# A change to a kernel

A Trainium2 kernel in Tile. Each change is traced through the code before it is run; then its result is given, and at the end why.

## The inputs

From the reference program:

~~~python
D_MODEL = 1024
BATCH = 1
SEQ = 512
DEPTH = 2
GLA_HEADS = 4
GLA_DK = D_MODEL // (4 * GLA_HEADS)
GLA_DV = D_MODEL // (2 * GLA_HEADS)
GLA_GATE_RANK = 16
GLA_GATE_TEMP = 16.0
GLA_CHUNK = 64
MOBA_HEADS = 8
MOBA_DH = D_MODEL // (2 * MOBA_HEADS)
MOBA_BLOCK = 256
MOBA_TOPK = 3
MOBA_QCHUNK = 32
CONV_CH = D_MODEL // 2
CONV_K = 3
POOL_CH = D_MODEL // 2
POOL_WINDOWS = (2, 4, 8, 16)
POOL_GROUP = POOL_CH // len(POOL_WINDOWS)
D_FF = 4 * D_MODEL
EPS = 1e-6
GLA_QK = GLA_HEADS * GLA_DK
GLA_V = GLA_HEADS * GLA_DV
MOBA_W = MOBA_HEADS * MOBA_DH
EVEN_SPLITS = (GLA_QK, GLA_QK, GLA_V, GLA_V, GLA_GATE_RANK, MOBA_W, MOBA_W, MOBA_W)
EVEN_IN = sum(EVEN_SPLITS)
ODD_SPLITS = (CONV_CH, CONV_CH, CONV_CH, POOL_CH)
ODD_IN = sum(ODD_SPLITS)
N_EVEN = (DEPTH + 1) // 2
N_ODD = DEPTH // 2
kernel_name = "hybrid_gla_moba_conv_pool_trunk"
_drawn_inputs = setup_inputs
def setup_inputs(seed: int = 0) -> dict:
    key = jax.random.key(seed)
    ks = jax.random.split(key, 16)
    f32 = jnp.float32
    def nrm(k, shape, fan_in):
        return jax.random.normal(k, shape, f32) * (fan_in ** -0.5)
    def gain(k, shape):
        return 1.0 + 0.02 * jax.random.normal(k, shape, f32)
    return {
        "x": jax.random.normal(ks[0], (BATCH, SEQ, D_MODEL), f32),
        "norm_mix": gain(ks[1], (DEPTH, D_MODEL)),
        "norm_mlp": gain(ks[2], (DEPTH, D_MODEL)),
        "w_o": nrm(ks[3], (DEPTH, D_MODEL, D_MODEL), D_MODEL),
        "w1": nrm(ks[4], (DEPTH, D_MODEL, D_FF), D_MODEL),
        "w2": nrm(ks[5], (DEPTH, D_FF, D_MODEL), D_FF),
        "even_w_in": nrm(ks[6], (N_EVEN, D_MODEL, EVEN_IN), D_MODEL),
        "gla_w_gate2": nrm(ks[7], (N_EVEN, GLA_GATE_RANK, GLA_QK), GLA_GATE_RANK),
        "gla_b_gate": 0.1 * jax.random.normal(ks[8], (N_EVEN, GLA_QK), f32),
        "gla_out_norm": gain(ks[9], (N_EVEN, GLA_DV)),
        "moba_q_norm": gain(ks[10], (N_EVEN, MOBA_DH)),
        "moba_k_norm": gain(ks[11], (N_EVEN, MOBA_DH)),
        "odd_w_in": nrm(ks[12], (N_ODD, D_MODEL, ODD_IN), D_MODEL),
        "conv_w": nrm(ks[13], (N_ODD, CONV_K, CONV_CH), CONV_K),
        "pool_w": nrm(ks[14], (N_ODD, len(POOL_WINDOWS), POOL_GROUP, POOL_GROUP), POOL_GROUP),
        "pool_scale": gain(ks[15], (N_ODD, POOL_CH)),
    }
def setup_inputs(seed=0):
    import zlib
    import numpy as np
    out = dict(_drawn_inputs(seed))
    spreads = {}
    factors = {'gla_b_gate': 2.681,
     'gla_out_norm': 13.836,
     'moba_q_norm': 8.0,
     'moba_k_norm': 8.0,
     'pool_scale': 26.186,
     'norm_mlp': 4.692}
    for name, (base, spread) in spreads.items():
        noise = np.random.default_rng([zlib.crc32(name.encode()), seed]).standard_normal(out[name].shape)
        drawn = base * np.exp(spread * noise) if base else spread * noise
        out[name] = jnp.asarray(drawn.astype(out[name].dtype))
    for name, factor in factors.items():
        out[name] = (out[name] * factor).astype(out[name].dtype)
    return out
~~~

## The kernel

This version passes the check below. Parts that the changes do not touch are left out, as marked.

~~~python
from contextlib import ExitStack
import concourse.bass as bass
import concourse.tile as tile
from concourse import mybir
from concourse._compat import with_exitstack
F32 = mybir.dt.float32
F32R = mybir.dt.float32r
U32 = mybir.dt.uint32
AF = mybir.ActivationFunctionType
ALU = mybir.AluOpType
AX = mybir.AxisListType
P = 128
S = 512
# ... lines 14 to 19 stand in the diff
V_PSC = 33
V_CONV = 37
V_QN = 49
V_KN = 50
V_CQ = 51
V_CK = 55
V_N = 59
C_ID = 0
C_ONE = 128
C_DIST = 256
C_RST = 768
C_ICNT = 1280
C_MASK = 1344
C_N = 1472
@with_exitstack
def kernel_body(
    ctx: ExitStack,
    tc: tile.TileContext,
    xT: bass.AP,
    w: bass.AP,
    vec: bass.AP,
# ... lines 41 to 45 left out
):
    nc = tc.nc
    act, dve, pool, pe = nc.scalar, nc.vector, nc.gpsimd, nc.tensor
    cp = ctx.enter_context(tc.tile_pool(name="cp", bufs=1))
    wp = ctx.enter_context(tc.tile_pool(name="wp", bufs=4))
    np_ = ctx.enter_context(tc.tile_pool(name="np", bufs=2))
    ps = ctx.enter_context(
        tc.tile_pool(name="ps", bufs=2, space=bass.MemoryType.PSUM, reuse_waits="tile")
    )
    x = cp.tile([P, KT, S], F32, name="x")
    A = cp.tile([P, 32, S], F32R, name="A")
    cn = cp.tile([P, C_N], F32, name="cn")
    vc = cp.tile([P, V_N], F32, name="vc")
    g2 = cp.tile([33, 256], F32, name="g2")
    eps_c = cp.tile([P, 1], F32, name="eps_c")
    one_c = cp.tile([P, 1], F32, name="one_c")
    act.preload_act_table_set("natural_log_exp_and_others")
    dve.memset(eps_c, EPS)
    dve.memset(one_c, 1.0)
    ident = cn[:, C_ID : C_ID + P]
    ones = cn[:, C_ONE : C_ONE + P]
    dist = cn[:, C_DIST : C_DIST + S]
    rst = cn[:, C_RST : C_RST + S]
    icnt = cn[:, C_ICNT : C_ICNT + 64].rearrange("p (g t) -> p g t", g=4)
    gmask = cn[:, C_MASK : C_MASK + P]
    def col(i, n=1):
        return vc[:, i : i + n]
    def mm_tile(name):
        return ps.tile([P, 2, S], F32, tag="mm", name=name, bufs=2)
    def m_tile(name, tag="tp"):
# ... lines 76 to 84 stand in the diff
        hi = wp.tile([P, 1024], F32R, tag="whi", name=f"whi{i}")
        lo = wp.tile([P, 1024], F32R, tag="wlo", name=f"wlo{i}")
# ... lines 87 to 125 stand in the diff
        dve.scalar_tensor_tensor(t, y0, -0.5 / n, y0, op0=ALU.mult, op1=ALU.mult)
        dve.scalar_tensor_tensor(t, vp, n * EPS, t, op0=ALU.add, op1=ALU.mult)
# ... lines 128 to 144 stand in the diff
        pe.matmul(o, ones, ss, start=True, stop=True)
        y0 = np_.tile([P, S], F32, tag="nt", name=f"y0_{name}")
        t = np_.tile([P, S], F32, tag="nt", name=f"t_{name}")
        rs = np_.tile([P, S], F32, tag="rs", name=f"rs_{name}", bufs=1)
        gain_rsqrt(rs, o, 1024.0, y0, t)
        return rs
    def bc2(t):
        return t[:, None, :].to_broadcast([P, 2, S])
    def x_add(o, n):
        dve.tensor_add(x[:, 2 * n : 2 * n + 2, :], x[:, 2 * n : 2 * n + 2, :], o)
    class Norm:
        def __init__(self, name, gcol):
# ... lines 157 to 164 stand in the diff
        with ExitStack() as c2:
            mp = c2.enter_context(tc.tile_pool(name=f"mp{l}", bufs=2, reuse_waits="tile"))
            E = mp.tile([P, 16, S], F32R, tag="E", name=f"E{l}", bufs=1)
            st = {}
            def aslot(f):
                i = f % 8
                if (f // 8) % 2 == 0:
                    return A[:, 16 + i, :], A[:, 24 + i, :]
                return E[:, i, :], E[:, 8 + i, :]
            def apair(f):
                i = f % 8
                if (f // 8) % 2 == 0:
                    return A[:, 16 + i : 18 + i, :], A[:, 24 + i : 26 + i, :]
                return E[:, i : i + 2, :], E[:, 8 + i : 10 + i, :]
            def m1(g):
                for q in range(4):
                    f = 8 * g + 2 * q
                    o = t_unit(f"m1_{l}_{f}", H)
                    if "rs" not in st:
                        st["rs"] = nrm.rs()
                    r = mp.tile([P, 2, S], F32, tag="r", name=f"r_{l}_{f}")
                    dve.scalar_tensor_tensor(r, o, 0.0, bc2(st["rs"]), op0=ALU.max, op1=ALU.mult)
                    act.activation(r, r, AF.Square)
                    hi, lo = apair(f)
                    act.copy(hi, r)
                    dve.tensor_sub(lo, r, hi.bitcast(F32))
            def m2(g):
                for n in range(4):
                    o = mm_tile(f"m2_{l}_{g}_{n}")
                    for b in range(2):
                        hi, lo = wblock()
                        hi = hi.rearrange("p (k n) -> p k n", k=4)
                        lo = lo.rearrange("p (k n) -> p k n", k=4)
                        for kk in range(4):
                            k = 4 * b + kk
                            ah, al = aslot(8 * g + k)
                            for j in range(2):
                                c = slice(j * P, (j + 1) * P)
                                mm3(o[:, j, :], hi[:, kk, c], lo[:, kk, c], ah, al, k == 0, k == 7)
                    x_add(o, n)
                    if g == 3:
                        for k in (2 * n, 2 * n + 1):
                            if nxt is not None:
                                nxt.step(k)
                            else:
                                nc.sync.dma_start(out[k * P : (k + 1) * P, :], x[:, k, :])
            m1(0)
            m1(1)
            m2(0)
            m1(2)
            m2(1)
# ... lines 216 to 238 stand in the diff
        qg = tiny[:, 8:12]
# ... lines 240 to 309 stand in the diff
        dve.tensor_sub(wst[:, :, 16:32], wr, wst[:, :, 0:16].bitcast(F32))
        o = m_tile("glr", "av")
        for k in range(KT):
            pe.matmul(o, wst[:, k, :], A[:, k, :], start=k == 0, stop=False)
            pe.matmul(o, wst[:, k, :], A[:, 8 + k, :], start=False, stop=k == KT - 1)
# ... lines 315 to 356 stand in the diff
                          km[:, p, :], start=True, stop=True)
# ... lines 358 to 523 stand in the diff
            op = c2.enter_context(tc.tile_pool(name="op", bufs=1, reuse_waits="tile"))
            pw = op.tile([P, 4, P], F32, name="pw")
            pwh = op.tile([P, 4, P], F32R, name="pwh")
            pwl = op.tile([P, 4, P], F32R, name="pwl")
            nc.scalar.dma_start(pw, poolw)
            act.copy(pwh, pw)
            dve.tensor_sub(pwl, pw, pwh.bitcast(F32))
            rs = None
            for g2_ in range(2):
                o = t_unit(f"u{g2_}", H)
                if rs is None:
                    rs = nrm.rs()
                    rs2 = op.tile([P, S], F32, name="rs2")
                    dve.tensor_mul(rs2, rs, rs)
                for j in range(2):
                    g = 2 * g2_ + j
                    PAD = 16
                    u = op.tile([P, PAD + S], F32, tag="u", name=f"u_{g}", bufs=2)
                    pool.memset(u[:, 0:PAD], 0.0)
                    dve.tensor_mul(u[:, PAD:], o[:, j, :], rs)
# ... lines 544 to 561 left out
            for c in range(2):
                o = t_unit(f"cg{c}", H)
                cg = op.tile([P, 2, S], F32, tag="cg", name=f"cg_{c}", bufs=2)
                dve.tensor_mul(cg, o, bc2(rs2))
                o = t_unit(f"xc{c}", H)
                z = op.tile([P, 2, S + 2], F32, tag="z", name=f"z_{c}", bufs=2)
                pool.memset(z[:, :, 0:2], 0.0)
                dve.tensor_mul(z[:, :, 2:], cg, o)
                y = op.tile([P, 2, S], F32, tag="y", name=f"y_{c}", bufs=2)
                for j in range(2):
                    ch = 2 * c + j
                    cw = [col(V_CONV + 3 * ch + i) for i in range(3)]
                    act.activation(y[:, j, :], z[:, j, 2:], AF.Copy, scale=cw[2])
                    dve.scalar_tensor_tensor(y[:, j, :], z[:, j, 1 : S + 1], cw[1], y[:, j, :], op0=ALU.mult,
                                             op1=ALU.add)
                    dve.scalar_tensor_tensor(y[:, j, :], z[:, j, 0:S], cw[0], y[:, j, :], op0=ALU.mult, op1=ALU.add)
                pool.tensor_mul(y, y, bc2(rs))
                o = t_unit(f"bg{c}", H)
                dve.tensor_mul(y, y, o)
                act.copy(A[:, 16 + 2 * c : 18 + 2 * c, :], y)
                dve.tensor_sub(A[:, 24 + 2 * c : 26 + 2 * c, :], y, A[:, 16 + 2 * c : 18 + 2 * c, :].bitcast(F32))
            for n in range(4):
# ... lines 584 to 591 stand in the diff
    odd_mixer(n2, n3)
    mlp(1, n3, None)
def _t_block(np, w, k0, n0, width):
    per = 1024 // width
    return w[k0 : k0 + per * P, n0 : n0 + width].reshape(per, P, width).transpose(1, 0, 2).reshape(P, 1024)
def _pair(np, blocks, w, ks, n0):
    for k0 in ks:
        blocks.append(_t_block(np, w, k0, n0, 256))
def _layout(np, i):
    x = i["x"]
    we, wodd = i["even_w_in"][0], i["odd_w_in"][0]
    w_o, w1, w2 = i["w_o"], i["w1"], i["w2"]
    qa, ka, va, ra, glr, qb, kb, vb = 0, 256, 512, 1024, 1536, 1552, 2064, 2576
    blocks = []
    def tok(n0):
        for b in range(4):
            blocks.append(_t_block(np, we, 256 * b, n0, 512))
    def mlp(l):
        def m1(g):
            for q in range(4):
                _pair(np, blocks, w1[l], (0, 512), (8 * g + 2 * q) * P)
        def m2(g):
            for n in range(4):
# ... lines 615 to 625 stand in the diff
        _pair(np, blocks, w_o[0], (0,), 256 * n)
    mlp(0)
    bg, cg, xc, u = 0, 512, 1024, 1536
    for r in range(2):
        _pair(np, blocks, wodd, (0, 512), u + 256 * r)
    for c in range(2):
        for b in (cg, xc, bg):
            _pair(np, blocks, wodd, (0, 512), b + 256 * c)
    for n in range(4):
        _pair(np, blocks, w_o[1], (512, 0), 256 * n)
    mlp(1)
    w = np.stack(blocks)
    h = np.arange(8)
    cq = np.repeat(-np.exp2(h - 2.0), 64).reshape(4, P).T
    ck = np.repeat(-np.exp2(2.0 - h) / 256.0, 64).reshape(4, P).T
    vec = np.concatenate(
        [
# ... lines 643 to 647 left out
            np.tile(i["moba_q_norm"].T, (2, 1)),
            np.tile(i["moba_k_norm"].T, (2, 1)),
# ... lines 650 to 652 left out
        axis=1,
# ... lines 654 to 656 left out
    dist = np.where(m - 384 > p, BIG, p - (m - 384))
# ... lines 658 to 660 left out
    con = np.concatenate(
        [
# ... lines 663 to 665 left out
            np.tile(np.where(np.arange(S) % 64 == 0, 0.0, 1.0), (P, 1)),
            np.tile(icnt, (P, 1)),
            mask,
        ],
        axis=1,
# ... lines 671 to 702 left out
~~~

## The check

Each version is built for the chip and then run in the instruction-level simulator with its race detector on. The run must end, and the outputs must be finite and agree with the reference within bounds. A version can fail by a data race, a semaphore race, a deadlock, NaN or inf, wrong values, a read of memory that it has not written, or a refusal by the build. The simulator fills memory that was never written with NaN and refuses most reads of bytes that still belong to an earlier tile. Tile gives a tile its slot at its first write; tiles of one tag take their slots in the order in which the code first writes them, while other ready work may be reordered; a deadlock over slots is found when the kernel is built.

## Change 1, to the kernel above

~~~diff
--- before.py
+++ after.py
@@ -14,6 +14,8 @@
 KT = 8
 EPS = 1e-6
 BIG = 1e30
+ATT_F = (0.7, 1.0, 1.0, 1.0, 0.7, 1.0)
+GLA_F = (0.8, 0.8, 0.8, 0.8)
 V_MIX = 0
 V_MLP = 16
 V_GLAN = 32
@@ -76,9 +78,8 @@
         return ps.tile([P, S], F32, tag=tag, name=name, bufs=2 if tag == "s" else 1)
     wcount = [0]
     ready = []
-    def wblock():
-        if ready:
-            return ready.pop(0)
+    AHEAD = 2
+    def emit_block():
         i = wcount[0]
         wcount[0] += 1
         raw = wp.tile([P, 1024], F32, tag="raw", name=f"raw{i}", bufs=2)
@@ -87,39 +88,67 @@
         nc.sync.dma_start(raw, w[i])
         act.copy(hi, raw)
         dve.tensor_sub(lo, raw, hi.bitcast(F32))
-        return hi, lo
+        ready.append((hi, lo))
+    def wblock():
+        while len(ready) < AHEAD + 1 and wcount[0] < w.shape[0]:
+            emit_block()
+        return ready.pop(0)
     def mm3(o, w_hi, w_lo, a_hi, a_lo, start, stop, swap=False):
         if swap:
             w_hi, w_lo, a_hi, a_lo = a_hi, a_lo, w_hi, w_lo
         pe.matmul(o, w_hi, a_hi, start=start, stop=False)
         pe.matmul(o, w_hi, a_lo, start=False, stop=False)
         pe.matmul(o, w_lo, a_hi, start=False, stop=stop)
-    def t_unit(name, acts, width=2):
+    def t_unit_g(name, acts):
         o = mm_tile(name)
         n = len(acts)
-        per = 1024 // (width * P)
-        for b in range(n // per):
+        for b in range(n // 4):
             hi, lo = wblock()
-            hi = hi.rearrange("p (k n) -> p k n", k=per)
-            lo = lo.rearrange("p (k n) -> p k n", k=per)
-            for kk in range(per):
-                k = b * per + kk
-                for j in range(width):
+            hi = hi.rearrange("p (k n) -> p k n", k=4)
+            lo = lo.rearrange("p (k n) -> p k n", k=4)
+            for kk in range(4):
+                k = b * 4 + kk
+                for j in range(2):
                     c = slice(j * P, (j + 1) * P)
                     mm3(o[:, j, :], hi[:, kk, c], lo[:, kk, c], A[:, acts[k][0], :], A[:, acts[k][1], :],
                         k == 0, k == n - 1)
+                if k < n - 1:
+                    yield
         return o
-    def tok_blocks():
-        return [wblock() for _ in range(4)]
-    def tok_unit(name, blocks, half):
-        o = mm_tile(name)
-        for k in range(KT):
-            hi, lo = blocks[k // 2]
-            c = slice((k % 2) * S, (k % 2 + 1) * S)
-            for j in range(2):
-                t = slice((2 * half + j) * P, (2 * half + j + 1) * P)
-                mm3(o[:, j, :], hi[:, c], lo[:, c], A[:, k, t], A[:, 8 + k, t], k == 0, k == KT - 1, swap=True)
-        return o
+    def drain(g):
+        while True:
+            try:
+                next(g)
+            except StopIteration as e:
+                return e.value
+    def t_unit(name, acts):
+        return drain(t_unit_g(name, acts))
+    def tok_g(name, evac):
+        blocks = []
+        for half in range(2):
+            o = mm_tile(f"{name}{half}")
+            for k in range(KT):
+                if half == 0 and k % 2 == 0:
+                    blocks.append(wblock())
+                hi, lo = blocks[k // 2]
+                c = slice((k % 2) * S, (k % 2 + 1) * S)
+                for j in range(2):
+                    t = slice((2 * half + j) * P, (2 * half + j + 1) * P)
+                    mm3(o[:, j, :], hi[:, c], lo[:, c], A[:, k, t], A[:, 8 + k, t], k == 0, k == KT - 1, swap=True)
+                if k == KT - 1:
+                    evac(half, o)
+                yield
+    class Pump:
+        def __init__(self, gen):
+            self.gen, self.acc = gen, 0.0
+        def __call__(self, n=1.0):
+            self.acc += n
+            while self.acc >= 1.0:
+                self.acc -= 1.0
+                next(self.gen, None)
+        def rest(self):
+            for _ in self.gen:
+                pass
     def gain_rsqrt(out_, vp, n, y0, t):
         act.activation(y0, vp, AF.Ln, scale=1.0 / n, bias=eps_c)
         act.activation(y0, y0, AF.Exp, scale=-0.5)
@@ -128,17 +157,17 @@
         dve.scalar_tensor_tensor(out_, t, 1.5, y0, op0=ALU.add, op1=ALU.mult)
     H = [(k, 8 + k) for k in range(KT)]
     O = [(16 + k, 24 + k) for k in range(KT)]
-    def split_h(k, gcol):
-        act.activation(A[:, k, :], x[:, k, :], AF.Copy, scale=col(gcol + k))
+    def split_h(k, gcol, src):
+        act.activation(A[:, k, :], src[:, k, :], AF.Copy, scale=col(gcol + k))
         dve.scalar_tensor_tensor(
-            A[:, 8 + k, :], x[:, k, :], col(gcol + k), A[:, k, :].bitcast(F32), op0=ALU.mult, op1=ALU.subtract
+            A[:, 8 + k, :], src[:, k, :], col(gcol + k), A[:, k, :].bitcast(F32), op0=ALU.mult, op1=ALU.subtract
         )
-    def sumsq(ss, k, name):
+    def sumsq(ss, k, name, src):
         if k == 0:
-            act.activation(ss, x[:, k, :], AF.Square)
+            act.activation(ss, src[:, k, :], AF.Square)
             return
         sq = np_.tile([P, S], F32, tag="nt", name=f"sq_{name}{k}")
-        act.activation(sq, x[:, k, :], AF.Square)
+        act.activation(sq, src[:, k, :], AF.Square)
         pool.tensor_add(ss, ss, sq)
     def norm_rs(ss, name):
         o = m_tile(f"nps_{name}")
@@ -157,8 +186,8 @@
             self.name, self.gcol = name, gcol
             self.ss = np_.tile([P, S], F32, tag="ss", name=f"ss_{name}", bufs=1)
         def step(self, k):
-            split_h(k, self.gcol)
-            sumsq(self.ss, k, self.name)
+            split_h(k, self.gcol, x)
+            sumsq(self.ss, k, self.name, x)
         def rs(self):
             return norm_rs(self.ss, self.name)
     def mlp(l, nrm, nxt):
@@ -216,23 +245,26 @@
             m1(3)
             m2(2)
             m2(3)
-    nc.sync.dma_start(vc, vec)
-    nrm = Norm("n0", V_MIX)
-    first = []
-    for k in range(KT):
-        nc.sync.dma_start(x[:, k, :], xT[:, k, :])
-        split_h(k, V_MIX)
-        if k % 2 == 0:
-            first.append(wblock())
-    ready.extend(first)
-    nc.sync.dma_start(cn, con)
-    nc.sync.dma_start(g2, wg2)
     def even_mixer(nrm, nxt):
         ops = ExitStack()
         kp = ops.enter_context(tc.tile_pool(name="kp", bufs=1, reuse_waits="tile"))
         gp = ops.enter_context(tc.tile_pool(name="gp", bufs=1, reuse_waits="tile"))
         ms = ExitStack()
         mp = ms.enter_context(tc.tile_pool(name="mb", bufs=2, reuse_waits="tile"))
+        order = ExitStack()
+        order.enter_context(tc.manual_schedule(engines={mybir.EngineType.PE}))
+        xin = kp.tile([P, KT, S], F32, name="xin")
+        for k in range(KT):
+            nc.sync.dma_start(xin[:, k, :], xT[:, k, :])
+            split_h(k, V_MIX, xin)
+            if k % 2 == 0:
+                emit_block()
+        nc.sync.dma_start(cn, con)
+        nc.sync.dma_start(g2, wg2)
+        wr = gp.tile([P, KT, 16], F32, name="wr")
+        nc.sync.dma_start(wr, wglr)
+        for k in range(KT):
+            sumsq(nrm.ss, k, "n0", xin)
         tiny = kp.tile([P, 64], F32, name="tiny")
         rs_t = tiny[:, 0:4]
         rs2_t = tiny[:, 4:8]
@@ -240,70 +272,85 @@
         pen = tiny[:, 16:32].rearrange("p (t h) -> p t h", t=2)
         for p in range(4):
             dve.tensor_mul(qg[:, p : p + 1], col(V_QN), col(V_CQ + p))
-        va = x[:, 0:4, :]
-        q1 = x[:, 4:6, :]
-        kc = x[:, 6, :].rearrange("p (a s t) -> p a s t", a=2, s=4)
-        rs = None
-        kT = kp.tile([P, 4, S], F32, name="kT", tag="kT", bufs=1)
-        qT = kp.tile([P, 4, S], F32, name="qT", tag="qT", bufs=1)
+        va = xin[:, 0:4, :]
+        q1 = xin[:, 4:6, :]
+        kc = xin[:, 6, :].rearrange("p (a s t) -> p a s t", a=2, s=4)
+        ra = xin[:, 7, :]
+        kT = x[:, 0:4, :]
+        qT = x[:, 4:8, :]
         vb = [A[:, i : i + 2, :].rearrange("p a (h d) -> p (a h) d", d=P) for i in (16, 18, 24, 26)]
-        for which, dst in (("k", kT), ("q", qT)):
-            blocks = tok_blocks()
-            for half in range(2):
-                o = tok_unit(f"{which}b{half}", blocks, half)
-                if rs is None:
-                    for k in range(KT):
-                        sumsq(nrm.ss, k, "n0")
-                    rs = nrm.rs()
-                    rp = m_tile("rs_tp")
-                    for t in range(4):
-                        pe.matmul(rp[:, 2 * t : 2 * t + 2], rs[:, t * P : (t + 1) * P], ident[:, 0:2], start=True,
-                                  stop=True)
-                    dve.tensor_copy(rs_t, rp[:, 0:8].rearrange("p (t two) -> p t two", two=2)[:, :, 0])
-                    dve.tensor_mul(rs2_t, rs_t, rs_t)
-                nm = f"{which}{half}"
-                sm = kp.tile([P, 4, 16], F32, tag="sm", name=f"sm_{nm}", bufs=2)
-                v, y0, tt, f = (sm[:, i, :].rearrange("p (t h) -> p t h", t=2) for i in range(4))
-                for j in range(2):
-                    sq = mp.tile([P, S], F32, tag="pt", name=f"sq_{nm}{j}", bufs=5)
-                    act.activation(sq, o[:, j, :], AF.Square)
-                    dve.tensor_reduce(v[:, j, :], sq.rearrange("p (h d) -> p h d", d=64), axis=AX.X, op=ALU.add)
-                hh = slice(2 * half, 2 * half + 2)
-                dve.tensor_mul(v, v, rs2_t[:, hh, None].to_broadcast([P, 2, 8]))
-                gain_rsqrt(f, v, 64.0, y0, tt)
-                dve.tensor_mul(f, f, rs_t[:, hh, None].to_broadcast([P, 2, 8]))
-                kns = []
-                for j in range(2):
-                    kn = mp.tile([P, S], F32, tag="pt", name=f"kn_{nm}{j}", bufs=5)
-                    dve.tensor_mul(
-                        kn.rearrange("p (h d) -> p h d", d=64),
-                        o[:, j, :].rearrange("p (h d) -> p h d", d=64),
-                        f[:, j, :, None].to_broadcast([P, 8, 64]),
-                    )
-                    kns.append(kn)
-                for p2 in range(2):
-                    tp = m_tile(f"tp_{nm}{p2}", "s")
-                    for pi in range(2):
-                        p = 2 * p2 + pi
-                        for j in range(2):
-                            pe.transpose(tp[:, (2 * pi + j) * P : (2 * pi + j + 1) * P],
-                                         kns[j][:, p * P : (p + 1) * P], ident)
-                    for pi in range(2):
-                        p = 2 * p2 + pi
-                        act.activation(dst[:, p, 2 * half * P : (2 * half + 2) * P],
-                                       tp[:, pi * 256 : (pi + 1) * 256], AF.Copy,
-                                       scale=col(V_KN) if which == "k" else qg[:, p : p + 1])
-        blocks = tok_blocks()
-        for half in range(2):
-            o = tok_unit(f"vb{half}", blocks, half)
+        G = gp.tile([P, 2, S], F32, name="G")
+        B = gp.tile([P, 2, S], F32, name="B")
+        eb = gp.tile([P, 2, S], F32, name="eb")
+        dec = gp.tile([P, 2, 4, 2], F32, name="dec")
+        dec2 = gp.tile([P, 2, 4], F32, name="dec2")
+        blast = gp.tile([P, 16], F32, name="blast")
+        sl = gp.tile([P, 4, S], F32, name="sl")
+        held = {}
+        def hold(which):
+            def f(half, o):
+                held[which, half] = o
+            return f
+        def qk_norm(which, half):
+            o = held[which, half]
+            nm = f"{which}{half}"
+            sm = kp.tile([P, 4, 16], F32, tag="sm", name=f"sm_{nm}", bufs=2)
+            v, y0, tt, f = (sm[:, i, :].rearrange("p (t h) -> p t h", t=2) for i in range(4))
+            for j in range(2):
+                sq = mp.tile([P, S], F32, tag="pt", name=f"sq_{nm}{j}", bufs=5)
+                act.activation(sq, o[:, j, :], AF.Square)
+                dve.tensor_reduce(v[:, j, :], sq.rearrange("p (h d) -> p h d", d=64), axis=AX.X, op=ALU.add)
+            hh = slice(2 * half, 2 * half + 2)
+            dve.tensor_mul(v, v, rs2_t[:, hh, None].to_broadcast([P, 2, 8]))
+            gain_rsqrt(f, v, 64.0, y0, tt)
+            dve.tensor_mul(f, f, rs_t[:, hh, None].to_broadcast([P, 2, 8]))
+            kns = []
+            for j in range(2):
+                kn = mp.tile([P, S], F32, tag="pt", name=f"kn_{nm}{j}", bufs=5)
+                dve.tensor_mul(
+                    kn.rearrange("p (h d) -> p h d", d=64),
+                    o[:, j, :].rearrange("p (h d) -> p h d", d=64),
+                    f[:, j, :, None].to_broadcast([P, 8, 64]),
+                )
+                kns.append(kn)
+            held[which, half] = kns
+        def qk_turn(which, half):
+            kns = held[which, half]
+            dst = kT if which == "k" else qT
+            for p2 in range(2):
+                tp = m_tile(f"tp_{which}{half}{p2}", "s")
+                for pi in range(2):
+                    p = 2 * p2 + pi
+                    for j in range(2):
+                        pe.transpose(tp[:, (2 * pi + j) * P : (2 * pi + j + 1) * P], kns[j][:, p * P : (p + 1) * P],
+                                     ident)
+                for pi in range(2):
+                    p = 2 * p2 + pi
+                    act.activation(dst[:, p, 2 * half * P : (2 * half + 2) * P], tp[:, pi * 256 : (pi + 1) * 256],
+                                   AF.Copy, scale=col(V_KN) if which == "k" else qg[:, p : p + 1])
+        def vb_evac(half, o):
             for j in range(2):
                 t = 2 * half + j
                 o8 = o[:, j, :].rearrange("p (h d) -> p h d", d=64)
                 act.activation(vb[t][:, :, 0:64], o8, AF.Copy, scale=rs_t[:, t : t + 1])
                 dve.scalar_tensor_tensor(vb[t][:, :, 64:128], o8, rs_t[:, t : t + 1],
                                          vb[t][:, :, 0:64].bitcast(F32), op0=ALU.mult, op1=ALU.subtract)
-        wr = gp.tile([P, KT, 16], F32, name="wr")
-        nc.sync.dma_start(wr, wglr)
+        def proj():
+            yield from tok_g("kb", hold("k"))
+            yield from tok_g("qb", hold("q"))
+            yield from tok_g("vb", vb_evac)
+        pj = Pump(proj())
+        pj(10)
+        rs = nrm.rs()
+        pj(4)
+        rp = m_tile("rs_tp")
+        for t in range(4):
+            pe.transpose(rp[:, t * P : (t + 1) * P], rs[:, t * P : (t + 1) * P], ident)
+        dve.tensor_copy(rs_t, rp.rearrange("p (t c) -> p t c", c=P)[:, :, 0])
+        dve.tensor_mul(rs2_t, rs_t, rs_t)
+        qk_norm("k", 0)
+        pj(2)
+        qk_norm("k", 1)
         wst = wp.tile([P, 1024], F32R, tag="whi", name="wst").rearrange("p (k n) -> p k n", k=KT)
         pool.memset(wst.bitcast(F32), 0.0)
         act.copy(wst[:, :, 0:16], wr)
@@ -315,42 +362,48 @@
         glr = np_.tile([33, S], F32, tag="nt", name="glr")
         dve.memset(glr, 1.0)
         dve.tensor_mul(glr[0:32, :], o[0:32, :], rs[0:32, :])
-        z = mm_tile("z")
+        pj(1)
+        qk_turn("k", 0)
+        pj(4)
+        qk_turn("k", 1)
+        pj(3)
+        qk_norm("q", 0)
         for p in range(2):
-            pe.matmul(z[:, p, :], g2[:, p * P : (p + 1) * P], glr, start=True, stop=True)
-        G = gp.tile([P, 2, S], F32, name="G")
-        B = gp.tile([P, 2, S], F32, name="B")
-        eb = gp.tile([P, 2, S], F32, name="eb")
-        act.activation(G, z, AF.Abs)
-        act.activation(G, G, AF.Exp, scale=-1.0)
-        act.activation(G, G, AF.Ln, bias=one_c)
-        dve.scalar_tensor_tensor(G, z, 0.0, G, op0=ALU.min, op1=ALU.subtract)
-        for p in range(2):
+            z = m_tile(f"z{p}", "s")
+            pe.matmul(z, g2[:, p * P : (p + 1) * P], glr, start=True, stop=True)
+            act.activation(G[:, p, :], z, AF.Abs)
+            act.activation(G[:, p, :], G[:, p, :], AF.Exp, scale=-1.0)
+            act.activation(G[:, p, :], G[:, p, :], AF.Ln, bias=one_c)
+            dve.scalar_tensor_tensor(G[:, p, :], z, 0.0, G[:, p, :], op0=ALU.min, op1=ALU.subtract)
             dve.tensor_tensor_scan(B[:, p, :], rst, G[:, p, :], 0.0, op0=ALU.mult, op1=ALU.add)
         act.activation(eb, B, AF.Exp, scale=1.0 / 16.0)
         act.activation(G, B, AF.Exp, scale=-1.0 / 16.0)
         b4 = B.rearrange("p a (c t) -> p (a c) t", t=64)
         eb4 = eb.rearrange("p a (c t) -> p (a c) t", t=64)
-        dec = gp.tile([P, 2, 4, 2], F32, name="dec")
-        dec2 = gp.tile([P, 2, 4], F32, name="dec2")
         dve.tensor_copy(dec.rearrange("p a s c -> p (a s c)"), eb4[:, :, 63])
         dve.tensor_mul(dec2, dec[:, :, :, 0], dec[:, :, :, 1])
-        blast = gp.tile([P, 16], F32, name="blast")
         dve.tensor_copy(blast, b4[:, :, 63])
         pool.tensor_sub(b4, blast[:, :, None].to_broadcast([P, 16, 64]), b4)
         act.activation(B, B, AF.Exp, scale=1.0 / 16.0)
         pool.tensor_mul(eb, eb, bc2(rs))
         pool.tensor_mul(G, G, bc2(rs))
         pool.tensor_mul(B, B, bc2(rs))
+        pj(5)
+        qk_turn("q", 0)
+        pj(3)
+        qk_norm("q", 1)
+        pj(5)
+        qk_turn("q", 1)
         km = kp.tile([P, 4, 2], F32, name="km", tag="km", bufs=1)
         dve.memset(km, 0.0)
-        gps = m_tile("gate", "av")
         for p in range(4):
             ks = kp.tile([P, 1], F32, tag="ksum", name=f"ks{p}", bufs=2)
             dve.tensor_reduce(ks, kT[:, p, 0:256], axis=AX.X, op=ALU.add)
             for h in range(2):
                 r = slice(64 * h, 64 * h + 64)
                 dve.tensor_mul(km[r, p, h : h + 1], ks[r], vc[r, V_CK + p : V_CK + p + 1])
+        pj(4)
+        gps = m_tile("gate", "av")
         for t in range(2):
             for p in range(4):
                 pe.matmul(gps[:, t * 8 + 2 * p : t * 8 + 2 * p + 2], qT[:, p, (2 + t) * P : (3 + t) * P],
@@ -358,166 +411,227 @@
         dve.tensor_scalar(pen, gps[:, 0:16].rearrange("p (t h) -> p t h", t=2), 0.0, 0.0, op0=ALU.mult,
                           op1=ALU.is_equal)
         dve.tensor_scalar(pen, pen, -BIG, BIG, op0=ALU.mult, op1=ALU.add)
-        for p in range(4):
-            of = mp.tile([P, S], F32, tag="of", name=f"of{p}")
-            for hh in range(2):
-                h = 2 * p + hh
-                slope = 2.0 ** -(h + 1)
-                r = slice(64 * hh, 64 * hh + 64)
-                av = m_tile(f"av{h}", "av")
-                for g in range(2):
-                    pts = []
-                    for ii in range(2):
-                        i = 2 * g + ii
-                        n = (i + 1) * P
-                        nm = f"{h}_{i}"
-                        s_ = m_tile(f"s_{nm}", "s")
-                        pe.matmul(s_[:, :n], qT[r, p, i * P : (i + 1) * P], kT[r, p, :n], start=True, stop=True)
-                        pt = mp.tile([P, S], F32, tag="pt", name=f"p_{nm}", bufs=5)
-                        ac = mp.tile([P, 4], F32, tag="ac", name=f"ac_{nm}", bufs=6)
-                        d0 = dist[:, 384 - P * i : 512]
-                        if i < 2:
-                            dve.tensor_tensor_reduce(pt[:, :n], d0, s_[:, :n], slope, 3e38, op0=ALU.add,
-                                                     op1=ALU.min, accum_out=ac[:, 1:2])
-                        else:
-                            dp = mp.tile([P, 256], F32, tag="dp", name=f"dp_{nm}")
-                            pool.tensor_scalar(dp, d0[:, :256], pen[:, i - 2, h : h + 1], None, op0=ALU.add)
-                            dve.tensor_tensor_reduce(pt[:, 256:n], d0[:, 256:n], s_[:, 256:n], slope, 3e38,
-                                                     op0=ALU.add, op1=ALU.min, accum_out=ac[:, 0:1])
-                            dve.tensor_tensor_reduce(pt[:, :256], dp, s_[:, :256], slope, ac[:, 0:1], op0=ALU.add,
-                                                     op1=ALU.min, accum_out=ac[:, 1:2])
-                        act.activation(pt[:, :n], pt[:, :n], AF.Exp, scale=-1.0, bias=ac[:, 1:2],
-                                       accum_out=ac[:, 2:3])
-                        dve.reciprocal(ac[:, 3:4], ac[:, 2:3])
-                        dve.tensor_scalar(pt[:, :n], pt[:, :n], ac[:, 3:4], None, op0=ALU.mult)
-                        pts.append(pt)
-                    for jj in range(g + 1):
-                        tp = m_tile(f"ptp_{h}_{g}{jj}")
-                        w_ = 512 if jj < g else 384
-                        c = 0
-                        spans = []
-                        for j in (2 * jj, 2 * jj + 1):
-                            c0 = c
-                            for ii in range(2):
-                                if 2 * g + ii >= j:
-                                    pe.transpose(tp[:, c : c + P], pts[ii][:, j * P : (j + 1) * P], ident)
-                                    c += P
-                            spans.append((j, c0, c))
-                        th = mp.tile([P, 2, S], F32R, tag="th", name=f"th_{h}_{g}{jj}", bufs=3)
-                        act.copy(th[:, 0, :w_], tp[:, :w_])
-                        dve.tensor_sub(th[:, 1, :w_], tp[:, :w_], th[:, 0, :w_].bitcast(F32))
-                        for j, c0, c1 in spans:
-                            q0 = (2 * g + 2) * P - (c1 - c0)
-                            for u in range(2):
-                                pe.matmul(av[:, q0 : (2 * g + 2) * P], vb[j][:, h, :], th[:, u, c0:c1],
-                                          start=j == 0 and u == 0, stop=j == 2 * g + 1 and u == 1)
-                lo_ = mp.tile([64, S], F32, tag="lo", name=f"lo{h}", bufs=1)
-                act.copy(lo_, av[64:128, :])
-                dve.tensor_add(of[r, :], av[0:64, :], lo_)
-            act.copy(A[:, 16 + 4 + p, :], of)
-            dve.tensor_sub(A[:, 24 + 4 + p, :], of, A[:, 16 + 4 + p, :].bitcast(F32))
-        ms.close()
-        sl = gp.tile([P, 4, S], F32, name="sl")
-        def silu(r2, o):
+        def c4(t):
+            return t.rearrange("p a (s c t) -> p a s c t", c=2, t=64)
+        q2, k1, k2 = eb, G, B
+        def va_evac(half, o):
             for j in range(2):
-                ra = x[:, 7, :]
+                t = 2 * half + j
+                act.activation(va[:, t, :], o[:, j, :], AF.Copy, scale=rs_t[:, t : t + 1])
+        def ra_g(r2):
+            o = yield from t_unit_g(f"ra{r2}", H)
+            for j in range(2):
                 s1 = sl[:, 2 * r2 + j, :]
                 dve.tensor_mul(ra, o[:, j, :], rs)
                 act.activation(s1, ra, AF.Exp, scale=-1.0)
                 act.activation(s1, s1, AF.Ln, bias=one_c)
                 act.activation(s1, s1, AF.Exp, scale=-1.0)
                 pool.tensor_mul(s1, s1, ra)
-        silu(0, t_unit("ra0", H))
-        def c4(t):
-            return t.rearrange("p a (s c t) -> p a s c t", c=2, t=64)
-        q = t_unit("qa", H)
-        q2 = eb
-        dve.scalar_tensor_tensor(q1, q, 0.125, eb, op0=ALU.mult, op1=ALU.mult)
-        for p in range(2):
-            pool.tensor_copy(c4(q2)[:, p, :, 0, :], c4(q1)[:, p, :, 0, :])
-            pool.tensor_mul(c4(q2)[:, p, :, 1, :], c4(q1)[:, p, :, 1, :],
-                            dec[:, p, :, 0, None].to_broadcast([P, 4, 64]))
-        kk_ = t_unit("ka", H)
-        k1, k2 = G, B
-        dve.tensor_mul(k1, kk_, G)
-        dve.tensor_mul(k2, kk_, B)
-        for p in range(2):
-            pool.tensor_copy(kc[:, p], c4(k2)[:, p, :, 0, :])
-            pool.tensor_mul(c4(k2)[:, p, :, 0, :], kc[:, p], dec[:, p, :, 1, None].to_broadcast([P, 4, 64]))
-        silu(1, t_unit("ra1", H))
-        blocks = tok_blocks()
-        for half in range(2):
-            o = tok_unit(f"va{half}", blocks, half)
-            for j in range(2):
-                t = 2 * half + j
-                act.activation(va[:, t, :], o[:, j, :], AF.Copy, scale=rs_t[:, t : t + 1])
+            yield
+        def fill():
+            q = yield from t_unit_g("qa", H)
+            dve.scalar_tensor_tensor(q1, q, 0.125, eb, op0=ALU.mult, op1=ALU.mult)
+            for p in range(2):
+                pool.tensor_copy(c4(q2)[:, p, :, 0, :], c4(q1)[:, p, :, 0, :])
+                pool.tensor_mul(c4(q2)[:, p, :, 1, :], c4(q1)[:, p, :, 1, :],
+                                dec[:, p, :, 0, None].to_broadcast([P, 4, 64]))
+            yield
+            kk_ = yield from t_unit_g("ka", H)
+            dve.tensor_mul(k1, kk_, G)
+            dve.tensor_mul(k2, kk_, B)
+            for p in range(2):
+                pool.tensor_copy(kc[:, p], c4(k2)[:, p, :, 0, :])
+                pool.tensor_mul(c4(k2)[:, p, :, 0, :], kc[:, p], dec[:, p, :, 1, None].to_broadcast([P, 4, 64]))
+            yield
+            yield from ra_g(0)
+            yield from tok_g("va", va_evac)
+            yield from ra_g(1)
+            for n in range(4):
+                o = yield from t_unit_g(f"wob{n}", O[4:8])
+                x_add(o, n)
+                yield
+        f = Pump(fill())
+        hs = {}
+        def s_step(h, g):
+            p, hh = divmod(h, 2)
+            slope = 2.0 ** -(h + 1)
+            r = slice(64 * hh, 64 * hh + 64)
+            for i in (2 * g, 2 * g + 1):
+                n = (i + 1) * P
+                nm = f"{h}_{i}"
+                s_ = m_tile(f"s_{nm}", "s")
+                pe.matmul(s_[:, :n], qT[r, p, i * P : (i + 1) * P], kT[r, p, :n], start=True, stop=True)
+                pt = mp.tile([P, S], F32, tag="pt", name=f"p_{nm}", bufs=5)
+                ac = mp.tile([P, 4], F32, tag="ac", name=f"ac_{nm}", bufs=6)
+                d0 = dist[:, 384 - P * i : 512]
+                if i < 2:
+                    dve.tensor_tensor_reduce(pt[:, :n], d0, s_[:, :n], slope, 3e38, op0=ALU.add, op1=ALU.min,
+                                             accum_out=ac[:, 1:2])
+                else:
+                    dp = mp.tile([P, 256], F32, tag="dp", name=f"dp_{nm}")
+                    pool.tensor_scalar(dp, d0[:, :256], pen[:, i - 2, h : h + 1], None, op0=ALU.add)
+                    dve.tensor_tensor_reduce(pt[:, 256:n], d0[:, 256:n], s_[:, 256:n], slope, 3e38, op0=ALU.add,
+                                             op1=ALU.min, accum_out=ac[:, 0:1])
+                    dve.tensor_tensor_reduce(pt[:, :256], dp, s_[:, :256], slope, ac[:, 0:1], op0=ALU.add,
+                                             op1=ALU.min, accum_out=ac[:, 1:2])
+                act.activation(pt[:, :n], pt[:, :n], AF.Exp, scale=-1.0, bias=ac[:, 1:2], accum_out=ac[:, 2:3])
+                dve.reciprocal(ac[:, 3:4], ac[:, 2:3])
+                dve.tensor_scalar(pt[:, :n], pt[:, :n], ac[:, 3:4], None, op0=ALU.mult)
+                hs[h, i] = pt
+        def t_step(h, g, jj):
+            tp = m_tile(f"ptp_{h}_{g}{jj}")
+            w_ = 512 if jj < g else 384
+            c = 0
+            spans = []
+            for j in (2 * jj, 2 * jj + 1):
+                c0 = c
+                for i in (2 * g, 2 * g + 1):
+                    if i >= j:
+                        pe.transpose(tp[:, c : c + P], hs[h, i][:, j * P : (j + 1) * P], ident)
+                        c += P
+                spans.append((j, c0, c))
+            th = mp.tile([P, 2, S], F32R, tag="th", name=f"th_{h}_{g}{jj}", bufs=3)
+            act.copy(th[:, 0, :w_], tp[:, :w_])
+            dve.tensor_sub(th[:, 1, :w_], tp[:, :w_], th[:, 0, :w_].bitcast(F32))
+            hs[h, g, jj] = th, spans
+        def a_step(h, g, jj):
+            p, hh = divmod(h, 2)
+            if g == 0:
+                hs["av"] = m_tile(f"av{h}", "av")
+                if hh == 0:
+                    hs["of"] = mp.tile([P, S], F32, tag="of", name=f"of{p}")
+            av = hs["av"]
+            th, spans = hs[h, g, jj]
+            for j, c0, c1 in spans:
+                q0 = (2 * g + 2) * P - (c1 - c0)
+                for u in range(2):
+                    pe.matmul(av[:, q0 : (2 * g + 2) * P], vb[j][:, h, :], th[:, u, c0:c1], start=j == 0 and u == 0,
+                              stop=j == 2 * g + 1 and u == 1)
+            if g == 1 and jj == 1:
+                r = slice(64 * hh, 64 * hh + 64)
+                of = hs["of"]
+                lo_ = mp.tile([64, S], F32, tag="lo", name=f"lo{h}", bufs=1)
+                act.copy(lo_, av[64:128, :])
+                dve.tensor_add(of[r, :], av[0:64, :], lo_)
+                if hh == 1:
+                    act.copy(A[:, 16 + 4 + p, :], of)
+                    dve.tensor_sub(A[:, 24 + 4 + p, :], of, A[:, 16 + 4 + p, :].bitcast(F32))
+        pj(1)
+        s_step(0, 0)
+        pj(2)
+        s_step(0, 1)
+        pj.rest()
+        for h in range(8):
+            last = h == 7
+            f(ATT_F[0])
+            t_step(h, 0, 0)
+            f(ATT_F[1])
+            if not last:
+                s_step(h + 1, 0)
+            a_step(h, 0, 0)
+            f(ATT_F[2])
+            t_step(h, 1, 0)
+            f(ATT_F[3])
+            if not last:
+                s_step(h + 1, 1)
+            a_step(h, 1, 0)
+            f(ATT_F[4])
+            t_step(h, 1, 1)
+            f(ATT_F[5])
+            a_step(h, 1, 1)
+        ms.close()
+        for k in range(KT):
+            nc.gpsimd.dma_start(x[:, k, :], xT[:, k, :])
         gl = ops.enter_context(tc.tile_pool(name="gl", bufs=1, reuse_waits="tile"))
         atts = []
-        for i in range(2):
-            a = gl.tile([P, 2, P], F32, name=f"att{i}")
+        sts = []
+        for p in range(2):
+            a = gl.tile([P, 2, P], F32, name=f"att{p}")
             pool.memset(a, 0.0)
             atts.append(a)
-        sts = []
-        for p in range(2):
             st = gl.tile([P, 2, P], F32, name=f"st{p}")
             pool.memset(st, 0.0)
             sts.append(st)
-        for s in range(4):
+        items = [(s, p) for s in range(4) for p in range(2)]
+        gt = {}
+        def g_att(n):
+            s, p = items[n]
             sc = slice(s * P, (s + 1) * P)
-            for p in range(2):
-                nm = f"{s}_{p}"
-                at = atts[p]
-                for h in range(2):
-                    r = slice(64 * h, 64 * h + 64)
-                    ap_ = m_tile(f"att_{nm}{h}", "s")
-                    pe.matmul(ap_[:, 0:P], k1[r, p, sc], q1[r, p, sc], start=True, stop=True)
-                    pe.matmul(ap_[0:64, 64:128], kc[r, p, s, :], q1[r, p, s * P + 64 : s * P + 128], start=True,
-                              stop=True)
-                    dve.copy_predicated(at[:, h, :], gmask.bitcast(U32), ap_[:, 0:P])
-                op = m_tile(f"o_{nm}", "av")
-                for h in range(2):
-                    hc = slice(h * P, (h + 1) * P)
-                    vs = va[:, s, (2 * p + h) * P : (2 * p + h + 1) * P]
-                    if s > 0:
-                        pe.matmul(op[:, hc], sts[p][:, h, :], q2[:, p, sc], start=True, stop=False)
-                    pe.matmul(op[:, hc], vs, at[:, h, :], start=s == 0, stop=True)
-                o3 = op[:, 0:256]
-                ob_ = gl.tile([P, 256], F32, tag="ob", name=f"ob_{nm}", bufs=2)
-                sq = gl.tile([P, 256], F32, tag="osq", name=f"osq_{nm}", bufs=2)
-                y0 = gl.tile([P, 256], F32, tag="oy0", name=f"oy0_{nm}", bufs=2)
-                act.activation(sq, o3, AF.Square)
-                act.copy(ob_, o3)
-                if s < 3:
-                    kt = m_tile(f"kt_{nm}")
-                    pe.transpose(kt[:, 0:P], k2[:, p, sc], ident)
-                    ks_ = gl.tile([P, P], F32, tag="ks", name=f"ks_{nm}", bufs=2)
-                    act.copy(ks_, kt[:, 0:P])
-                    dp_ = m_tile(f"ds_{nm}")
-                    for h in range(2):
-                        pe.matmul(dp_[64 * h : 64 * h + 64, 0:P], ks_[:, 64 * h : 64 * h + 64],
-                                  va[:, s, (2 * p + h) * P : (2 * p + h + 1) * P], start=True, stop=True)
-                    for h in range(2):
-                        r = slice(64 * h, 64 * h + 64)
-                        dve.scalar_tensor_tensor(sts[p][r, h, :], sts[p][r, h, :], dec2[r, p, s : s + 1],
-                                                 dp_[r, 0:P], op0=ALU.mult, op1=ALU.add)
-                vp = m_tile(f"ov_{nm}")
-                pe.matmul(vp[:, 0:256], ones, sq, start=True, stop=True)
-                gain_rsqrt(y0, vp[:, 0:256], 128.0, y0, sq)
-                dve.tensor_mul(ob_, ob_, y0)
-                ob3 = ob_.rearrange("p (h t) -> p h t", h=2)
-                dve.scalar_tensor_tensor(ob3, ob3, col(V_GLAN), sl[:, 2 * p : 2 * p + 2, sc], op0=ALU.mult,
-                                         op1=ALU.mult)
-                act.copy(A[:, 16 + 2 * p : 18 + 2 * p, sc], ob3)
-                dve.tensor_sub(A[:, 24 + 2 * p : 26 + 2 * p, sc], ob3,
-                               A[:, 16 + 2 * p : 18 + 2 * p, sc].bitcast(F32))
-        for k in range(KT):
-            nc.gpsimd.dma_start(x[:, k, :], xT[:, k, :])
-        for n in range(4):
-            x_add(t_unit(f"wob{n}", O[4:8]), n)
+            for h in range(2):
+                r = slice(64 * h, 64 * h + 64)
+                ap_ = m_tile(f"att_{n}{h}", "s")
+                pe.matmul(ap_[:, 0:P], k1[r, p, sc], q1[r, p, sc], start=True, stop=True)
+                pe.matmul(ap_[0:64, 64:128], kc[r, p, s, :], q1[r, p, s * P + 64 : s * P + 128], start=True,
+                          stop=True)
+                dve.copy_predicated(atts[p][:, h, :], gmask.bitcast(U32), ap_[:, 0:P])
+        def g_kt(n):
+            s, p = items[n]
+            if s == 3:
+                return
+            kt = m_tile(f"kt_{n}")
+            pe.transpose(kt[:, 0:P], k2[:, p, s * P : (s + 1) * P], ident)
+            gt["ks", n] = gl.tile([P, P], F32, tag="ks", name=f"ks_{n}", bufs=2)
+            act.copy(gt["ks", n], kt[:, 0:P])
+        def g_ds(n):
+            s, p = items[n]
+            if s == 3:
+                return
+            ks_ = gt["ks", n]
+            dp_ = m_tile(f"ds_{n}")
+            for h in range(2):
+                pe.matmul(dp_[64 * h : 64 * h + 64, 0:P], ks_[:, 64 * h : 64 * h + 64],
+                          va[:, s, (2 * p + h) * P : (2 * p + h + 1) * P], start=True, stop=True)
+            for h in range(2):
+                r = slice(64 * h, 64 * h + 64)
+                dve.scalar_tensor_tensor(sts[p][r, h, :], sts[p][r, h, :], dec2[r, p, s : s + 1], dp_[r, 0:P],
+                                         op0=ALU.mult, op1=ALU.add)
+        def g_o(n):
+            s, p = items[n]
+            op = m_tile(f"o_{n}", "av")
+            for h in range(2):
+                hc = slice(h * P, (h + 1) * P)
+                vs = va[:, s, (2 * p + h) * P : (2 * p + h + 1) * P]
+                if s > 0:
+                    pe.matmul(op[:, hc], sts[p][:, h, :], q2[:, p, s * P : (s + 1) * P], start=True, stop=False)
+                pe.matmul(op[:, hc], vs, atts[p][:, h, :], start=s == 0, stop=True)
+            ob_ = gl.tile([P, 256], F32, tag="ob", name=f"ob_{n}", bufs=4)
+            sq = gl.tile([P, 256], F32, tag="osq", name=f"osq_{n}", bufs=2)
+            act.activation(sq, op[:, 0:256], AF.Square)
+            act.copy(ob_, op[:, 0:256])
+            gt["o", n] = ob_, sq
+        def g_ov(n):
+            s, p = items[n]
+            sc = slice(s * P, (s + 1) * P)
+            ob_, sq = gt["o", n]
+            y0 = gl.tile([P, 256], F32, tag="oy0", name=f"oy0_{n}", bufs=2)
+            vp = m_tile(f"ov_{n}", "av")
+            pe.matmul(vp[:, 0:256], ones, sq, start=True, stop=True)
+            gain_rsqrt(y0, vp[:, 0:256], 128.0, y0, sq)
+            dve.tensor_mul(ob_, ob_, y0)
+            ob3 = ob_.rearrange("p (h t) -> p h t", h=2)
+            dve.scalar_tensor_tensor(ob3, ob3, col(V_GLAN), sl[:, 2 * p : 2 * p + 2, sc], op0=ALU.mult, op1=ALU.mult)
+            act.copy(A[:, 16 + 2 * p : 18 + 2 * p, sc], ob3)
+            dve.tensor_sub(A[:, 24 + 2 * p : 26 + 2 * p, sc], ob3, A[:, 16 + 2 * p : 18 + 2 * p, sc].bitcast(F32))
+        g_att(0)
+        g_kt(0)
+        for n in range(8):
+            f(GLA_F[0])
+            g_o(n)
+            if n < 7:
+                g_att(n + 1)
+            f(GLA_F[1])
+            g_ds(n)
+            g_ov(n)
+            f(GLA_F[2])
+            if n < 7:
+                g_kt(n + 1)
+            f(GLA_F[3])
+        f.rest()
         for n in range(4):
             x_add(t_unit(f"woa{n}", O[0:4]), n)
             nxt.step(2 * n)
             nxt.step(2 * n + 1)
+        order.close()
         ops.close()
     def odd_mixer(nrm, nxt):
         with ExitStack() as c2:
@@ -584,8 +698,10 @@
                 x_add(t_unit(f"wo1_{n}", O[4:8] + O[0:4]), n)
                 nxt.step(2 * n)
                 nxt.step(2 * n + 1)
+    nc.sync.dma_start(vc, vec)
+    n0 = Norm("n0", V_MIX)
     n1 = Norm("n1", V_MLP)
-    even_mixer(nrm, n1)
+    even_mixer(n0, n1)
     n2 = Norm("n2", V_MIX + 8)
     mlp(0, n1, n2)
     n3 = Norm("n3", V_MLP + 8)
@@ -615,11 +731,11 @@
                 _pair(np, blocks, w2[l], (1024 * g, 1024 * g + 512), 256 * n)
         m1(0), m1(1), m2(0), m1(2), m2(1), m1(3), m2(2), m2(3)
     tok(kb), tok(qb), tok(vb)
-    _pair(np, blocks, we, (0, 512), ra)
     _pair(np, blocks, we, (0, 512), qa)
     _pair(np, blocks, we, (0, 512), ka)
+    _pair(np, blocks, we, (0, 512), ra)
+    tok(va)
     _pair(np, blocks, we, (0, 512), ra + 256)
-    tok(va)
     for n in range(4):
         _pair(np, blocks, w_o[0], (512,), 256 * n)
     for n in range(4):
~~~

### Trace

1. Hunks in order.
- Constants: `ATT_F`, `GLA_F` set the pace of a filler generator.
- `wblock` becomes `emit_block` plus a read-ahead (`AHEAD = 2`); tags `raw` (2), `whi`, `wlo` (4 each).
- `t_unit` and `tok_unit` become generators `t_unit_g`, `tok_g`; PSUM tag `mm` (2 tiles of two banks). `Pump` counts fractions in `acc`.
- `split_h` and `sumsq` take a source, and `Norm.step` passes them `x`.
- `even_mixer`: PE under `manual_schedule`; new `xin` in `kp`; `kT`, `qT` become views of `x`; `sl` is created early in `gp`; the k/q/v projection runs through `pj`.
- Gate: `z` moves from `mm` to two `s` tiles.
- Attention: `s_step`, `t_step`, `a_step` with `f(...)` between; the filler does qa, ka, ra0, va, ra1, wob.
- GLA: `g_att`, `g_kt`, `g_ds`, `g_o`, `g_ov`, again with `f(...)`; `ob` has 4 buffers.
- The `n0` set-up moves to the end, and the weight layout becomes qa, ka, ra, va, ra+256.

2. Weight order. The generator consumes kb, qb, vb, qa, ka, ra0, va, ra1, wob, woa, and `_layout` now lists the same. Four blocks are emitted first, so the first pop leaves three ready. The values match.

3. Weight slots: can a read-ahead starve PE? In kb, the pop at k=4 emits block 4, which needs block 0's `whi` slot. Block 0 is last used in half 1, k=1. PE meets no use of block 4 until qb, so the wait ends. `wst` is the seventh `whi` tile, after blocks 0 to 5, and takes block 2's place. Block 2 ends at half 1, k=5, within the 16 steps issued before the `glr` matmuls. Block 7 then waits for `wst`, whose matmuls come before qb k=2. The va phase repeats the pattern. This closes by PE order.

4. Does each `qk_norm` find its tile? `pj(10)`, `pj(4)`: 14 steps; `held["k",0]` was set at step 8. `pj(2)` gives 16, so k1 is held. Then 1, 4, 3 give 24, where q0 is set; 5 and 3 give 32, where q1 is set. `qb0` needs kb0's `mm` slot, freed by `qk_norm("k", 0)`, whose `rs_t` comes from transposes issued at step 14. No cycle.

5. `pt` slots in attention. At `s_step(h + 1, 1)`, two tiles of (h,1), two of (h+1,0) and two new ones make six against five. The sixth waits for `t_step(h, 1, 1)`. The PE instructions between are the score matmul into `s`, the filler and `a_step(h, 1, 0)`, none of which reads the sixth `pt`; the transposes then read tiles already made. It closes.

6. Space in bytes per partition: cp about 89152; wp 40960; np 8192; kp 17248; gp 21152; mp (pt 10240, of 4096, ac 192, dp 2048, th 12288, lo 2048) 30912. The sum is 207616 against about 208 KiB. The Trainium skill gives about 208 KiB usable on trn2. It fits.

7. `x` as `kT` and `qT`: the reload `nc.gpsimd.dma_start(x[:, k, :], ...)` is written after every attention step, and `x_add` must follow it. The first wob evacuation needs filler step 52; attention supplies about 43. That order holds.

8. Filler step numbers. `t_unit_g` with eight acts yields seven times; the eighth `next` runs k=7, the evacuation and the trailing `yield`. So qa takes 1–8, ka 9–16, ra0 17–24, va 25–40, ra1 41–48. The writes of `sl[:, 2:4, :]` (`s1 = sl[:, 2 * r2 + j, :]` with r2=1) are traced only inside `next` number 48.

9. Who reads them first? `g_ov(n)` takes `sl[:, 2 * p : 2 * p + 2, sc]`. For n=0, p=0: rows 0 and 1, from ra0, fine. For n=1, p=1: rows 2 and 3. Are 48 steps done by then? Attention adds 8 × 5.4 = 43.2. GLA n=0 adds 3.2, giving 46.4; n=1 adds 0.8 (47.2) and 0.8 before `g_ov(1)`: nominally 48.0 exactly. So the float sum decides.

10. Count in v = 2^-53. The double 0.7 is 0x16666666666666 v, which is 0.4v below 0.7. The double 0.8 is 0x1999999999999A v, which is 0.4v above. Both are even, as is 1.0 = 2^53 v. `acc` stays below 2, where every multiple of 2v is representable, so no addition or subtraction rounds. Sixteen 0.7 terms contribute −6.4v and six 0.8 terms +2.4v. The total is 48 − 4v. After 47 calls `acc` is 1 − 4v, and `while self.acc >= 1.0` is false. The 48th `next` does not run before `g_ov(1)`.

11. Consequence. At `g_ov(1)`, ra1 has issued k=0 to 6 only. The `dve.scalar_tensor_tensor(ob3, ob3, col(V_GLAN), sl[:, 2 * p : 2 * p + 2, sc], ...)` for p=1, s=0 is traced before any write of rows 2 and 3. Tile's dependencies follow trace order, so the late ra1 write becomes a write after this read and cannot supply it. `sl` is a `gp` tile written only by `ra_g`, and no printed line writes those bytes earlier. The read meets unwritten memory, columns 0 to 127 of rows 2 and 3. The next `f(GLA_F[2])` runs step 48, so later items with p=1 are sound.

12. Remaining GLA places. `va` is complete at step 40, and q1, k1, kc at step 16, all before `g_att(0)`. `op` and `vp` share the one `av` slot in sequence, each evacuated by ACT or DVE. `nxt.step` comes after `f.rest()`. Nothing further shows.

13. Weighing: the fault depends on Python arithmetic at trace time, so it occurs on every schedule. It should appear first as a read of bytes in `sl` that were never written; any NaN (from the fill) in the output would follow from it.

Verdict before the run: it reads memory that it has not written, or goes out of bounds (chance of passing: 5 in 100).

### Result

The version read memory that it had not written, or went out of bounds.

~~~text
RuntimeError: Attempt to read data for sbuf tensor sl_177 (id: 43) accessed memory that's uninitialized
~~~

## Trying a fix

Steps 10 and 11 found it: `sl_177` is `sl`, read by `g_ov(1)` while `acc` stands at 1 − 4v, short of `self.acc >= 1.0`, so filler step 48 is untraced. The message prints no offset. `Pump` must count that nominal whole; one comparison serves every pace.

~~~diff
--- before.py
+++ after.py
@@ -144,5 +144,5 @@
         def __call__(self, n=1.0):
             self.acc += n
-            while self.acc >= 1.0:
+            while self.acc >= 1.0 - 1e-9:
                 self.acc -= 1.0
                 next(self.gen, None)
~~~

Step 48 now runs at `f(GLA_F[1])` of n=1, so `ra_g(1)` writes rows 2 and 3 before `g_ov(1)` is traced. The allowance far exceeds the deficit of 4v and adds no step beyond the nominal count. Attention still ends at step 43, before wob, so the reload of `x` keeps its place. Slightly earlier filler steps change the PE order; a hidden slot wait or wrong value there remains the risk. Chance of passing: 90 in 100.

The patched version passed the check.

The pass confirms that one comparison cures the fault: call 48 now precedes `g_ov(1)`. It takes back no part of the change. It does not show margin, since the pace still reaches 48 with nothing to spare; a test before `g_ov(1)` that `ra_g(1)` has finished would hold for other values of `ATT_F` and `GLA_F`. No run tested the other hunks alone, and the patched version was not run on a chip.

## Why change 1 failed

The rule comes from the code: emission order fixes which value a read gets, so a write traced after a read can only follow it. The kernel before the change was safe because `silu(1, t_unit("ra1", H))` stood before the GLA loop, whatever the pace. On a chip (not run) the same order would multiply stale SBUF bytes into `A`, giving wrong values.

The trace in hindsight. The forecast before the run was right, and steps 8 to 11 decided it and hold. The tally of 43.2, 46.4, 47.2 and nominal 48.0 recounts, as do the space total of 207616 bytes and the projection counts 14, 16, 24 and 32. The failing run settles that unwritten `sl` bytes were read; that `g_ov(1)` read them remains the code's inference. The pass of the patched version, which differs in one comparison, bears out the rounding count. Steps 3 to 7 found no earlier failure, and none was reported.

To carry over. When straight-line producers become a generator advanced by fractional steps, count the exact floating-point calls made before each consumer is emitted, and require a completion test where the nominal sum only just reaches the needed call.
